# A change to a kernel

A Trainium2 kernel in Tile. Each change is traced through the code before it is run; then its result is given, and at the end why.

## The inputs

From the reference program:

~~~python
D_MODEL = 1024
BATCH = 1
SEQ = 1024
DEPTH = 1
PLE_DIM = 256
EXPAND = 2
D_MIX = EXPAND * D_MODEL
D_HGRN = D_MIX // 2
D_FOX = D_MIX - D_HGRN
HGRN_HEAD_DIM = 128
HGRN_HEADS = D_HGRN // HGRN_HEAD_DIM
FOX_HEAD_DIM = 64
FOX_HEADS = D_FOX // FOX_HEAD_DIM
HGRN_CHUNK = 32
FOX_BLOCK = 128
NORM_EPS = 1e-6
D_IN = 4 * D_HGRN + 4 * D_FOX + FOX_HEADS
SPLIT_POINTS = tuple(D_HGRN * j for j in range(1, 5)) + tuple(4 * D_HGRN + D_FOX * j for j in range(1, 5))
DEPTH_2 = 2
GRID_W = 64
CTX_LEN = 256
N_MIXERS = 2
HEAD_DIM = 64
N_HEADS = D_MODEL // HEAD_DIM
A_KV_HEADS = 4
A_GROUPS = N_HEADS // A_KV_HEADS
A_WINDOW = 128
A_BLOCK = 128
A_INNER = N_HEADS * HEAD_DIM
A_KV_DIM = A_KV_HEADS * HEAD_DIM
A_IN_DIM = 2 * A_INNER + 2 * A_KV_DIM
B_KH_MAX = 8
B_KW = 16
B_QW = 16
B_REG_W = 2 * B_KW
B_INNER = N_HEADS * HEAD_DIM
B_IN_DIM = 4 * B_INNER
ROPE_BASE = 10000.0
LN_EPS = 1e-5
NEG_INF = -1e30
DEEPNORM_ALPHA = (2.0 * DEPTH_2) ** 0.25
N_LAYERS_B = DEPTH_2 // 2
def setup_inputs(seed=0):
    out = dict(first_inputs(seed))
    for name, value in second_inputs(seed + 1).items():
        if name != "x":
            out[name + "_2"] = value
    return out
def setup_inputs(seed=0):
    import zlib
    import numpy as np
    out = dict(_drawn_inputs(seed))
    spreads = {}
    factors = {'b_ada_2': 8.0, 'a_sink_2': 45.56, 'b_rel_bias_2': 4.457, 'ctx_2': 2.828}
    for name, (base, spread) in spreads.items():
        noise = np.random.default_rng([zlib.crc32(name.encode()), seed]).standard_normal(out[name].shape)
        drawn = base * np.exp(spread * noise) if base else spread * noise
        out[name] = __import__('jax').numpy.asarray(drawn.astype(out[name].dtype))
    for name, factor in factors.items():
        out[name] = (out[name] * factor).astype(out[name].dtype)
    return out
~~~

## The kernel

This version passes the check below. Parts that the changes do not touch are left out, as marked.

~~~python
from contextlib import ExitStack
import numpy as np
import concourse.bass as bass
import concourse.tile as tile
from concourse import mybir
from concourse.masks import make_identity
F32 = mybir.dt.float32
F32R = mybir.dt.float32r
BF16 = mybir.dt.bfloat16
I32 = mybir.dt.int32
U32 = mybir.dt.uint32
AF = mybir.ActivationFunctionType
# ... lines 13 to 16 left out
P = 128
BIG = 3.0e38
# ... lines 19 to 21 left out
class Item:
    __slots__ = ("cost", "fn", "w")
    def __init__(self, cost, fn, w=None):
        self.cost, self.fn, self.w = cost, fn, w
def merge(main, fill, span=1.0):
    tm = max(1.0, sum(x.cost for x in main) * span)
    tf = sum(x.cost for x in fill)
    out, i, done, acc = [], 0, 0.0, 0.0
    for it in main:
        while i < len(fill) and done + 0.5 * fill[i].cost <= tf * min(1.0, acc / tm):
            out.append(fill[i])
            done += fill[i].cost
            i += 1
        out.append(it)
        acc += it.cost
    return out + fill[i:]
def mix(items, extra, first=2, step=3):
    out = list(items)
    for x, it in enumerate(extra):
        out.insert(min(first + x * (step + 1), len(out)), it)
    return out
class Kern:
    def __init__(self, tc, ctx, a, out):
        self.tc, self.nc, self.a, self.out = tc, tc.nc, a, out
        nc = self.nc
        self.const = ctx.enter_context(tc.tile_pool(name="const", bufs=1))
        self.wp = ctx.enter_context(tc.tile_pool(name="w", bufs=2))
# ... lines 49 to 55 stand in the diff
                      ("vh_d", [1024, 1024]), ("vx_d", [1024, 1024]),
                      ("gate_d", [4, 1024]), ("h_d", [1024, 1024]), ("y2_d", [8, P, 1280]), ("h2_d", [1024, 1024]),
                      ("hc2_d", [256, 1024]), ("v_d", [1280, 1024]), ("y3_d", [8, P, 1024]),
                      ("rp_d", [16, 23, 64]), ("t_d", [16, 3, 16, 736])):
            setattr(self, n, self.dram.tile(sh, F32, name=n, tag=n))
    def run(self, items):
        ws = [it.w for it in items if isinstance(it.w, tuple)]
# ... lines 63 to 65 left out
        def load_to(k, must=False):
            nonlocal n_load
            while n_load <= min(k, len(ws) - 1):
                src, c0, ncol, k0, nk = ws[n_load][:5]
# ... lines 70 to 73 left out
                raw = self.wp.tile([P, nk, ncol], F32, name="raw", tag="raw", bufs=RAW_BUFS)
                self.nc.sync.dma_start(
                    out=raw, in_=src[k0 * P:(k0 + nk) * P, c0:c0 + ncol].rearrange("(k p) c -> p k c", p=P))
                W[n_load] = raw
                n_load += 1
        def hi_to(k):
            nonlocal n_hi
            while n_hi <= min(k, n_load - 1):
# ... lines 82 to 87 left out
        def split_to(k):
            nonlocal n_split
            hi_to(k)
            while n_split <= min(k, n_load - 1):
                if ws[n_split][5] == "split":
                    raw, hi = W[n_split]
                    lo = self.wp.tile(list(raw.shape), F32R, name="wlo", tag="wlo")
                    self.split_lo(raw, hi, lo)
# ... lines 96 to 106 stand in the diff
            load_to(idx, idx)
            load_to(idx + 1, idx)
            split_to(idx)
            hold = len(it.w) > 6 and it.w[6] == "hold"
            if not hold:
                hi_to(idx + 1)
                if it.cost > 1400:
                    split_to(idx + 1)
            it.fn(W.pop(idx))
# ... lines 116 to 119 left out
    def bank(self, tag, shape):
        return self.ps.tile(shape, F32, name=tag, tag=tag, bufs=self.BANKS[tag])
    def drip(self, n=99):
# ... lines 123 to 128 stand in the diff
        i1 = pool.tile([P, n], I32, name=tag + "i", tag=tag + "i")
        V = nc.vector
        ops = [lambda: V.tensor_scalar(out=m, in0=x, scalar1=mean, scalar2=eps, op0=ALU.mult, op1=ALU.add),
               lambda: V.tensor_scalar(out=i1, in0=m.bitcast(I32), scalar1=1, scalar2=None,
                                       op0=ALU.logical_shift_right),
               lambda: V.tensor_scalar(out=y.bitcast(I32), in0=i1, scalar1=-1.0, scalar2=float(0x5F3759DF),
                                       op0=ALU.mult, op1=ALU.add)]
        for _ in range(3):
            ops += [lambda: V.tensor_tensor(out=w, in0=y, in1=y, op=ALU.mult),
                    lambda: V.scalar_tensor_tensor(out=w, in0=w, scalar=-0.5, in1=m, op0=ALU.mult, op1=ALU.mult),
                    lambda: V.scalar_tensor_tensor(out=y, in0=w, scalar=1.5, in1=y, op0=ALU.add, op1=ALU.mult)]
        self.drops += ops
        if not later:
# ... lines 142 to 146 left out
    def split_hi(self, x, hi, eng="pool"):
        if eng == "pool":
            self.nc.gpsimd.tensor_scalar(out=hi, in0=x, scalar1=1.0, scalar2=0.0, op0=ALU.mult, op1=ALU.add)
# ... lines 150 to 158 left out
    def mm3(self, ps, pairs, first=True, last=True):
# ... lines 160 to 166 left out
        return [[self.up.tile(list(shape), F32R, name=f"u{p}{q}", tag=f"u{p}{q}") for q in range(4)] for p in "hl"]
    def ctx_u(self, pool):
        return [pool.tile([P, 8, 256], F32R, name=f"uc{p}", tag=f"uc{p}") for p in "hl"]
# ... lines 170 to 173 left out
    def proj(self, src, c0, chunks, evac, tag="pz"):
        st = {}
        out = []
        for ci, (t0, n) in enumerate(chunks):
            for part in range(4):
                def fn(w=None, ci=ci, t0=t0, n=n, part=part):
# ... lines 180 to 191 left out
    def stream(self, src, c0, nk, xT, toks, consume, alloc=None):
        st = {}
        out = []
        for k0 in range(0, nk, 2):
            for x, t in enumerate(toks):
                def fn(w=None, k0=k0, x=x, t=t):
# ... lines 198 to 215 left out
    def phase_f(self):
# ... lines 217 to 219 left out
        (sb, s1, sm), close = self.pools(("fs", 2), ("fc", 1), ("fm", 2))
        nw = s1.tile([P, 8], F32, name="nw", tag="nw")
# ... lines 222 to 232 left out
        def norm(ts):
            ss = sm.tile([P, 4], F32, name="ss", tag="ss")
            for j, t in enumerate(ts):
                sq = s1.tile([P, 1024], BF16, name="sq", tag="sq", bufs=2)
                nc.scalar.activation(out=sq, in_=xs[t], func=AF.Square, accum_out=ss[:, j:j + 1])
            n = len(ts)
            r = self.rsqrt(sm, ss[:, 0:n], n, 1.0 / 1024, 1e-6, f"n{n}r")
            for j, t in enumerate(ts):
                x = xs[t]
                if j % 2 == 0:
                    nc.vector.tensor_scalar_mul(out=x, in0=x, scalar1=r[:, j:j + 1])
                else:
                    nc.scalar.activation(out=x, in_=x, func=AF.Copy, scale=r[:, j:j + 1])
# ... lines 246 to 259 left out
        def f_head(h):
            pend = []
# ... lines 262 to 266 left out
            def post():
# ... lines 268 to 270 left out
                for pz, e, t0 in pend:
                    lf = sb.tile([P, 512], F32, name="lf", tag=f"lf{t0}")
                    kk = sb.tile([P, 512], F32, name="kk", tag=f"kk{t0}")
# ... lines 274 to 318 left out
        def values(c0, dst, th, ch):
            def consume(t, acc):
                vs = sb.tile([P, 512], F32, name="vs", tag="vs")
# ... lines 322 to 342 left out
        items = [Item(0, start), Item(0, lambda: norm((0, 1))), Item(0, None, "next"),
                 Item(0, lambda: norm((2, 3))), Item(0, lambda: load_x((4, 5, 6, 7)))]
        items += [Item(436, lambda k=k: transp(0, k)) for k in range(8)]
        items += vals[0][:2] + [Item(0, lambda: norm((4, 5, 6, 7))), Item(0, load_small)]
        items += merge(vals[0][2:], [Item(436, lambda k=k: transp(1, k)) for k in range(8)], 0.8)
        items.append(Item(0, lower))
# ... lines 349 to 354 left out
        for part in order:
# ... lines 356 to 359 left out
            post = nxt
            if part is order[0]:
# ... lines 362 to 368 stand in the diff
        w_in = a["w_in"][0]
        d = {}
        def start():
            (sb, s1), d["close"] = self.pools(("hs", 2), ("h1", 1))
# ... lines 373 to 384 left out
            at, kl = [], []
            for i in range(2):
                at.append(s1.tile([P, 4, P], F32, name="at", tag=f"at{i}"))
                kl.append({64: s1.tile([P, 4, 64], F32, name="kl64", tag=f"kl64_{i}")})
                for h in (32, 16, 8, 4, 2):
                    kl[i][h] = s1.tile([P, 512], F32, name=f"kl{h}", tag=f"kl{h}_{i}")
# ... lines 391 to 400 left out
                t = d["sb"].tile([P, 4, 192], F32, name="qq", tag=f"qq{t0}")
# ... lines 402 to 407 left out
                t = d["sb"].tile([P, 512], F32, name="sg", tag=f"sg{t0}")
# ... lines 409 to 427 left out
        for i, (g, n) in enumerate(seq):
# ... lines 429 to 439 left out
            def fn(g=g, n=n, todo=tuple(todo), extra=tuple(extra)):
# ... lines 441 to 450 left out
            main[slot].append(Item(costs[n], fn))
        items = [Item(0, start), Item(0, lambda: load_v(0)), Item(0, groups[0]["load"])]
# ... lines 453 to 455 left out
        items.append(Item(0, lambda: clear(1)))
        for h in range(8):
# ... lines 458 to 461 left out
                    ada.insert(3 * x, Item(0, lambda: self.drip(4)))
                main[h][-1:-1] = ada
# ... lines 464 to 470 stand in the diff
        h, hf = divmod(g, 2)
        sl = slice(hf * 512, (hf + 1) * 512)
        s = d["g"][g] if "g" in d and g in d["g"] else {}
        c4 = lambda t: t.rearrange("p (c t) -> p c t", c=4)
        def load():
            sb = d["sb"]
            for n, src in (("lf", self.lf_d), ("kk", self.kk_d)):
                s[n] = sb.tile([P, 512], F32, name=n, tag=n)
                nc.sync.dma_start(out=s[n], in_=src[h, :, sl])
        def prep_st():
            sb = d["sb"]
            s["b128"] = sb.tile([P, 512], F32, name="b128", tag="b128", bufs=1)
            s["b32"] = sb.tile([P, 512], F32, name="b32", tag="b32", bufs=1)
            for c in (P, 32):
                nc.vector.tensor_tensor_scan(out=s[f"b{c}"], data0=d["rs"][c], data1=s["lf"], initial=0.0,
                                             op0=ALU.mult, op1=ALU.add)
            b4 = c4(s["b128"])
            ke = s["ke"] = sb.tile([P, 4, P], F32, name="ke", tag="ke", bufs=1)
            nc.vector.tensor_tensor(out=ke, in0=b4[:, :, 127:128].to_broadcast([P, 4, P]), in1=b4, op=ALU.subtract)
            nc.scalar.activation(out=ke, in_=ke, func=AF.Exp)
            nc.gpsimd.tensor_tensor(out=ke, in0=ke, in1=c4(s["kk"]), op=ALU.mult)
        def prep_level(lv):
            sb = d["sb"]
            kl = d["kl"][g % 2]
# ... lines 495 to 543 left out
            Ss = d["sb"].tile([P, 4, P], F32, name="Ss", tag="Ss")
# ... lines 545 to 555 left out
        def level(lv):
            kl, at = d["kl"][g % 2], d["at"][g % 2]
# ... lines 558 to 588 left out
        def out():
# ... lines 590 to 599 left out
            sq = sb.tile([P, 4, P], BF16, name="sq", tag="sq", bufs=1)
# ... lines 601 to 603 left out
            on = s["on"] = sb.tile([P, 4, P], F32, name="on", tag="on", bufs=1)
            def scale():
                for c in range(4):
                    nc.scalar.activation(out=on[:, c, :], in_=o[:, c, :], func=AF.Copy, scale=r[:, c:c + 1])
            self.drops.append(scale)
        def out_t():
            ot = self.bank("tr", [P, 4, P])
            for c in range(4):
                nc.tensor.transpose(ot[:, c, :], s["on"][:, c, :], self.ident)
            y = d["sb"].tile([P, 512], F32, name="y", tag="y")
            nc.vector.scalar_tensor_tensor(out=y, in0=ot.rearrange("p c t -> p (c t)"), scalar=d["gnh"][:, h:h + 1],
                                           in1=d["sg"][g], op0=ALU.mult, op1=ALU.mult)
            nc.sync.dma_start(out=self.y_d[h, :, sl], in_=y)
            s.clear()
        prep = {"ST1": prep_st, "L1": prep_l1}
        pe = {"ST1": st1, "ST2": st2, "L1": level1, "O": out, "OT": out_t}
        for lv in (64, 32, 16, 8, 4, 2):
# ... lines 621 to 648 stand in the diff
    def soft(self, sb, L, parts, init, extra=0):
        nc = self.nc
        m = sb.tile([P, 2], F32, name="m", tag="m", bufs=4)
        n = 0
        for i, (S, b, w) in enumerate(parts):
            nc.vector.tensor_tensor_reduce(out=L[:, n:n + w], in0=S, in1=b, scale=-1.0, scalar=init,
                                           op0=ALU.add, op1=ALU.min, accum_out=m[:, i:i + 1])
            init = m[:, i:i + 1]
            n += w
# ... lines 658 to 674 stand in the diff
            tr = self.bank("tr", [P, 4, P])
            for k in range(c):
                nc.tensor.transpose(tr[:, k, :], Ls[i][:, (k0 + k) * P:(k0 + k + 1) * P], self.ident)
            nc.scalar.activation(out=pTs[i][:, k0:k0 + c, :], in_=tr[:, 0:c, :], func=AF.Copy)
            if k0 + c == u["nk"]:
                Ls.pop(i)
        def pv(p):
            a, b = units[2 * p], units[2 * p + 1]
            ov = a["out"]()
            for x in range(a["nk"]):
                for e, u in enumerate((a, b)):
                    nc.tensor.matmul(out=ov[64 * e:64 * e + 64], lhsT=u["vs"](x), rhs=pTs[2 * p + e][:, x, :],
                                     start=(x == 0), stop=(x == a["nk"] - 1))
            pTs.pop(2 * p)
            pTs.pop(2 * p + 1)
            if finish[p]:
                finish[p]()
        for s in range(n + 3):
            items = segs[min(s, n - 1) // seg]
            if 0 <= s - 2 < n:
                for k0 in range(0, units[s - 2]["nk"], 4):
# ... lines 696 to 699 left out
            if s >= 4 and s % 2 == 0 or s == n + 2:
# ... lines 701 to 703 left out
                if p * 2 + 1 < n:
                    items.append(Item(276 * units[2 * p]["nk"], lambda p=p: pv(p)))
        return segs
    def phase_x(self):
# ... lines 708 to 712 left out
        def start():
            (sb, s1), d["close"] = self.pools(("xs", 2), ("x1", 1))
# ... lines 715 to 719 left out
        def load(j):
            sb = d["sb"]
            d["V"][j] = sb.tile([P, 8, P], F32, name="V", tag="V")
            nc.sync.dma_start(out=d["V"][j], in_=self.vx_d[:, j * P:(j + 1) * P].rearrange("(t p) c -> p t c", p=P))
            d["fb"][j] = [sb.tile([P, 1024], F32, name=f"fb{i}", tag=f"fb{i}") for i in range(2)]
# ... lines 725 to 744 stand in the diff
                t = d["sb"].tile([P, 512], F32, name="sg", tag="sg", bufs=3)
                self.silu_gate(pz, t)
                d["sg"][j, t0 // 512] = t
            return evac
        def unit(j, qb, i):
            nk = qb + 1
            hf, qq = divmod(qb, 4)
            def score():
                kh, kl = d["k"][j]
                fb = d["fb"][j][i]
                st = d["q"][j, hf][i][:, qq * P:(qq + 1) * P]
                parts = []
                for c0 in range(0, nk * P, 512):
                    n = min(512, nk * P - c0)
                    last = c0 + n == nk * P
                    S = self.bank("S", [P, 512])
                    self.scores(S[:, 0:n], st, (kh[i][:, c0:c0 + n], kl[i][:, c0:c0 + n]), not last)
                    if last:
# ... lines 763 to 770 stand in the diff
                return d["ov"][:, qq, :]
            return {"score": score, "nk": nk, "width": 8, "out": out, "cost": 110 * nk + 120,
                    "vs": lambda x: d["V"][j][:, x, 64 * i:64 * i + 64]}
        def finish(j, hf):
            def fn():
                y = d["sg"][j, hf]
                nc.vector.scalar_tensor_tensor(out=y, in0=d["ov"].rearrange("p c t -> p (c t)"), scalar=0.5,
                                               in1=d["sg"][j, hf], op0=ALU.mult, op1=ALU.mult)
                nc.sync.dma_start(out=self.y_d[8 + j, :, hf * 512:(hf + 1) * 512], in_=y)
                if j == 7:
                    self.y_done.add(hf)
            return fn
        half = CHUNKS[:2]
        rhalf = half[::-1]
        items = [Item(0, None, "next"), Item(0, start), Item(0, lambda: load(0))]
# ... lines 786 to 788 left out
        units, fin = [], []
        for j in range(8):
            for qb in (7, 6, 5, 4, 3, 2, 1, 0):
                units += [unit(j, qb, i) for i in range(2)]
                fin.append(finish(j, qb // 4) if qb % 4 == 0 else None)
        for j, main in enumerate(self.attend(units, fin, 16)):
            fill = self.proj(w_in, 7168 + j * P, rhalf, g_evac(j)) if j else []
            if j < 7:
                fill += self.proj(w_in, 5120 + (j + 1) * P, half, k_evac(j + 1))
                fill.append(Item(0, lambda j=j: load(j + 1)))
# ... lines 799 to 802 left out
                items += merge(main, fill, 0.95)
            else:
# ... lines 805 to 811 stand in the diff
        def fn(raw, g):
            if g == 0:
                self.Y[th] = [[None] * 4, [None] * 4]
            if g % 2 == 0:
                for p in range(2):
                    self.Y[th][p][g // 2] = self.up.tile([P, 4, 512], F32R, name=f"u{'hl'[p]}{g // 2}",
                                                     tag=f"u{'hl'[p]}{g // 2}")
            s = slice(g % 2 * 2, g % 2 * 2 + 2)
            self.split(raw, *(self.Y[th][p][g // 2][:, s, :] for p in range(2)), "act")
        return [Item(1, lambda raw, g=g: fn(raw, g), (src, th * 512, 512, 2 * g, 2, "raw",
                                                      lambda g=g: g < 7 or th in self.y_done))
                for g in range(8)]
    def ada_setup(self):
        nc, a, cp = self.nc, self.a, self.const
        self.mod = [cp.tile([P, 24, 2], F32, name=f"mod{l}", tag=f"mod{l}") for l in range(2)]
# ... lines 827 to 875 left out
        tmp = sb.tile([P, n], F32, name="tmp", tag="tmp", bufs=2)
# ... lines 877 to 880 left out
    def mod_items(self, l, r, hs, t0, pool):
        nc = self.nc
        def fn(k):
# ... lines 884 to 890 left out
    def phase_o(self):
        nc, a = self.nc, self.a
        d = {}
        def start():
# ... lines 895 to 900 left out
            d["fn"] = s1.tile([P, 1024], F32, name="fn", tag="fn")
# ... lines 902 to 904 left out
            pr = d["sb"].tile([P, 4, 256], F32, name="pr", tag="pr", bufs=1)
# ... lines 906 to 914 left out
        def w_out(th, ch):
# ... lines 916 to 921 left out
            it = self.stream(a["w_out"][0], ch * 512, 16,
# ... lines 923 to 934 left out
        def gate(th, ch):
            gs = {}
            def consume(t, acc):
                g = gs[t] = d["sb"].tile([P, 512], F32, name="g", tag="g", bufs=4)
                nc.scalar.activation(out=g, in_=acc, func=AF.Tanh, scale=0.5)
            it = self.stream(a["w_ple_gate"][0], ch * 512, 8,
# ... lines 941 to 953 left out
        def norm(th):
            st = {}
            def square(t):
                sb = d["sb"]
                if t == 0:
                    st["ss"] = sb.tile([P, 4], F32, name="ss", tag="ss")
                sq = sb.tile([P, 1024], BF16, name="sq", tag="sq", bufs=1)
                nc.scalar.activation(out=sq, in_=d["h1"][th][t], func=AF.Square, accum_out=st["ss"][:, t:t + 1])
            def root(x):
                if x == 0:
                    st["r"] = self.rsqrt(d["sb"], st["ss"], 4, 1.0 / 1024, 1e-6, "or", True)
                self.drip(2 if x < 5 else 99)
            def scale(t):
                h = d["h1"][th][t]
                nc.vector.scalar_tensor_tensor(out=h, in0=h, scalar=st["r"][:, t:t + 1], in1=d["fn"], op0=ALU.mult,
                                               op1=ALU.mult)
                r0 = th * 512 + t * P
                nc.sync.dma_start(out=self.h_d[r0:r0 + P, :], in_=h)
            return [Item(1, lambda t=t: square(t)) for t in range(4)] + [Item(1, lambda x=x: root(x))
                                                                        for x in range(6)] + [
                Item(1, lambda t=t: scale(t)) for t in range(4)]
        def new_u():
            self.U = self.new_u()
        def mod(th):
            return self.mod_items(0, 0, lambda: d["h1"][th], th * 512, lambda: d["sb"])
# ... lines 979 to 984 left out
        items = [Item(0, start), Item(0, lambda: load_p(1))]
        o11, y0 = w_out(1, 1), self.load_y(0)
# ... lines 987 to 991 left out
        items += merge(w_out(0, 1), t_h(1) + [Item(0, lambda: load_p(0))], 0.6)
        items += s10 + s11[:4] + [p10] + s11[4:] + [Item(0, new_u)]
# ... lines 994 to 1000 stand in the diff
        d = {"q": {}, "k": {}, "sg": {}}
        def start():
            (uc,), d["close_u"] = self.pools(("auc", 1),)
            self.UC = self.ctx_u(uc)
            (s1, sb), d["close"] = self.pools(("a1", 1), ("as", 2))
            self.asb = d["sb"] = sb
            for n, src, w in (("cos", a["c_cos"], 1024), ("sin", a["c_sin"], 1024), ("wm", a["c_win"], 384),
                              ("sk", a["a_sink_2"].to_broadcast([P, 16]), 16)):
                d[n] = s1.tile([P, w], F32, name=n, tag=n)
                nc.sync.dma_start(out=d[n], in_=src)
            zr = s1.tile([P, 1], F32, name="zr", tag="zr")
            nc.vector.memset(zr, 0.0)
            d["zr"] = zr.to_broadcast([P, 256])
            nc.vector.tensor_scalar_mul(out=d["sk"], in0=d["sk"], scalar1=-1.0)
        def ctx_mod(k0):
            def fn(raw):
# ... lines 1017 to 1023 left out
        def values(toks):
            st = {}
            def fn(x, w=None):
# ... lines 1027 to 1037 left out
                if y:
                    nc.scalar.activation(out=self.VA[:, t - 1:t + 1, :],
                                         in_=st["pz"].rearrange("p (t c) -> p t c", t=2), func=AF.Copy)
            out = [Item(0, lambda w: fn(0, w), (w_in, 1280, 256, 0, 4, "split")),
                   Item(2600, lambda w: fn(0, w), (w_in, 1280, 256, 4, 4, "split", "hold"))]
            return out + [Item(2600, lambda x=x: fn(x)) for x in range(1, len(toks))]
        def rope(pz, t0):
            sb = d["sb"]
            t1 = sb.tile([P, 512], F32, name="t1", tag="t1", bufs=1)
            t2 = sb.tile([P, 512], F32, name="t2", tag="t2", bufs=1)
            nc.vector.tensor_tensor(out=t1, in0=pz, in1=d["cos"][:, t0:t0 + 512], op=ALU.mult)
            nc.vector.stream_shuffle(out=t2, in_=pz, mask=[(i + 16) % 32 for i in range(32)])
# ... lines 1050 to 1068 stand in the diff
                t = d["sb"].tile([P, n], F32, name="sg", tag="sg", bufs=3)
                self.silu_gate(pz, t)
                d["sg"][i, t0] = t
            return evac
        def unit(i, qb, e):
            kv = i // 2
            win = [k for k in (qb - 1, qb, qb + 1) if 0 <= k < 8] if qb < 8 else []
            nw = len(win) * P
            kbs = win + [8, 9]
            hd = 2 * i + e
            def score():
                k = [d["k"][kv // 2][p][kv % 2] for p in range(2)]
                st = d["q"][i, qb // 4][e][:, qb % 4 * P:(qb % 4 + 1) * P]
                parts = []
                if nw:
                    S = self.bank("S", [P, nw])
                    c0 = win[0] * P
                    self.scores(S, st, [x[:, c0:c0 + nw] for x in k])
                    moff = (win[0] - (qb - 1)) * P
                    parts.append((S, d["wm"][:, moff:moff + nw], nw))
                S = self.bank("S", [P, 256])
# ... lines 1090 to 1099 stand in the diff
                    d["ov"] = self.bank("ov", [P, 4, P])
                return d["ov"][:, qq, :]
            return {"score": score, "nk": len(kbs), "width": 5, "out": out, "cost": 120 * len(kbs),
                    "vs": lambda x: self.VA[:, kbs[x], kv * 64:kv * 64 + 64]}
        def finish(i, t0, n):
            def fn():
                y = d["sg"][i, t0]
                nc.vector.scalar_tensor_tensor(out=y, in0=d["ov"][:, 0:n // P, :].rearrange("p c t -> p (c t)"),
                                               scalar=0.5, in1=d["sg"][i, t0], op0=ALU.mult, op1=ALU.mult)
                nc.sync.dma_start(out=self.y2_d[i, :, t0:t0 + n], in_=y)
                if i == 7:
                    self.y_done.add(("a", t0))
            return fn
        vals = values((4, 5, 6, 7))
        items = merge(vals, norm, 0.8) + mod1 + close_o + [Item(0, start)]
# ... lines 1115 to 1118 left out
        units, fin = [], []
        for i in range(8):
            for qb in range(10):
                units += [unit(i, qb, e) for e in range(2)]
                fin.append(finish(i, (qb // 4) * 512, 512 if qb < 8 else 256) if qb in (3, 7, 9) else None)
        for i, main in enumerate(self.attend(units, fin, 20)):
# ... lines 1125 to 1131 left out
            if i < 7:
                items += merge(main, fill, 0.95)
            else:
# ... lines 1135 to 1141 stand in the diff
        sl = slice(ch * 512, (ch + 1) * 512)
        tm = sb.tile([P, 512], F32, name="tm", tag="tm")
        nc.vector.tensor_tensor(out=tm, in0=acc, in1=gate[:, sl], op=ALU.mult)
        nc.vector.scalar_tensor_tensor(out=h[:, sl], in0=h[:, sl], scalar=ALPHA, in1=tm, op0=ALU.mult, op1=ALU.add)
# ... lines 1146 to 1183 left out
    def phase_ln0(self):
# ... lines 1185 to 1202 left out
        def load_y(g):
            c0, nt = G[g][:2]
            n = nt * P
            def fn(raw, kg):
                if kg == 0:
                    d["y"][g] = [[], []]
                    for p in range(2):
                        for q in range(2):
                            t = f"u{'hl'[p]}{q}" if g == 0 else f"y{p}{q}"
                            d["y"][g][p].append((self.up if g == 0 else d["s1"]).tile(
                                [P, 4, 512], F32R, name=t, tag=t))
                x = kg % 2 * 2
                yh, yl = (d["y"][g][p][kg // 2][:, x:x + 2, 0:n] for p in range(2))
                self.split(raw, yh, yl, "act")
            return [Item(1, lambda raw, kg=kg: fn(raw, kg),
                         (y2, c0, n, 2 * kg, 2, "raw", lambda: ("a", c0) in self.y_done)) for kg in range(4)]
# ... lines 1219 to 1229 left out
        def norm(g):
            c0, nt, res, dst, gr = G[g]
            def store(t, h):
                if dst is not None:
                    r0 = c0 + t * P
                    nc.sync.dma_start(out=dst[r0:r0 + P, :], in_=h)
            return self.ln_norm(lambda: (d["sb"], d["h"][g], d["lg"], d["lb"]), store)(nt)
# ... lines 1237 to 1241 left out
        def mod(g):
            return self.mod_items(1, G[g][4], lambda: d["h"][g], G[g][0], lambda: d["sb"])
        items = [Item(0, start)] + loads(0) + merge(out(0, 0), load_y(1)) + out(0, 1)
        o10, o11 = out(1, 0), out(1, 1)
        items += loads(1) + merge(o10, norm(0) + [Item(1, new_u)]) + merge(o11, mod(0) + load_y(2))
# ... lines 1247 to 1253 stand in the diff
        w_in = a["b_w_in_2"][0]
        CS = (0, 8, 24, 32)
        CT = (0, 1, 1, 2)
        d = {"q": {}, "k": {}, "sg": {}, "V": {}, "bt": {}}
        def start():
            (s1, sb), d["close"] = self.pools(("b1", 1), ("bs", 2))
# ... lines 1260 to 1264 left out
            zr = s1.tile([P, 1], F32, name="zr", tag="zr")
            nc.vector.memset(zr, 0.0)
            d["zr"] = zr.to_broadcast([P, 256])
        def values(toks, ch):
            def consume(t, acc):
                vs = self.lsb.tile([P, 512], F32, name="vs", tag="tm")
                nc.scalar.activation(out=vs, in_=acc, func=AF.Copy)
                nc.sync.dma_start(out=self.v_d[t * P:(t + 1) * P, ch * 512:(ch + 1) * 512], in_=vs)
            return self.stream(w_in, 2048 + ch * 512, 8, lambda k, t: self.ucols(k, t * P, P), toks, consume)
        def load_v(i):
            src = self.v_d[0:1024, i * P:(i + 1) * P].rearrange("(r c) d -> r c d", c=64)
            def load(x):
# ... lines 1277 to 1282 left out
                else:
                    rc, c = divmod(x, 4)
                    nc.sync.dma_start(out=V[:, x, :], in_=src[4 * rc:4 * rc + 4, CS[c]:CS[c] + 32, :])
            return [Item(1, lambda x=x: load(x)) for x in range(17)]
# ... lines 1287 to 1303 stand in the diff
                t = d["sb"].tile([P, 512], F32, name="sg", tag="sg", bufs=2)
                self.silu_gate(pz, t)
                d["sg"][i, t0 // 512] = t
            return evac
        def bias(i, rg, e, ct):
            b = d["sb"].tile([P, 384], F32, name="bt", tag=f"bt{e}")
            o = ((2 * i + e) * 3 + ct) * 16 * 736 + (4 - 4 * rg) * 32
# ... lines 1311 to 1313 left out
            nc.gpsimd.tensor_tensor(out=bv, in0=bv, op=ALU.add,
                                    in1=d["mr"][:, rg, :].rearrange("p (r o) -> p r o", o=1).to_broadcast([P, 12, 32]))
            nc.gpsimd.tensor_tensor(out=bv, in0=bv, op=ALU.add,
                                    in1=d["mc"][:, ct, :].rearrange("p (o c) -> p o c", o=1).to_broadcast([P, 12, 32]))
            d["bt"][i, rg, e, ct] = b
        order = [(i, rg, ct, e) for i in range(8) for rg in range(2) for ct in range(3) for e in range(2)]
        def unit(i, rg, cb, e):
            ct = CT[cb]
            def score():
                x = order.index((i, rg, ct, e))
                for y in order[x:x + 3]:
                    key = (y[0], y[1], y[3], y[2])
                    if key not in d["bt"]:
                        bias(*key)
                k = [d["k"][i][p][e] for p in range(2)]
                st = d["q"][i, rg][e][:, cb, :]
                S1 = self.bank("S", [P, 384])
                self.scores(S1.rearrange("p (r c) -> p r c", c=32), st,
                            [x[:, 0:1024].rearrange("p (r c) -> p r c", c=64)
                             [:, 4 * rg:4 * rg + 12, CS[cb]:CS[cb] + 32] for x in k])
# ... lines 1334 to 1341 stand in the diff
                return d["ov"][:, cb, :]
            vt = [(rg + x) * 4 + cb for x in range(3)] + [16, 17]
            return {"score": score, "nk": 5, "width": 5, "out": out, "cost": 600,
                    "vs": lambda x: d["V"][i][:, vt[x], 64 * e:64 * e + 64]}
        def finish(i, rg):
            def fn():
                y = sg = d["sg"][i, rg]
                for q in range(8):
                    nc.vector.scalar_tensor_tensor(
                        out=y[:, q * 64:(q + 1) * 64].rearrange("p (b c) -> p b c", b=4),
                        in0=d["ov"][:, :, (7 - q) * 16:(8 - q) * 16], scalar=0.5,
                        in1=sg[:, q * 64:(q + 1) * 64].rearrange("p (b c) -> p b c", b=4), op0=ALU.mult,
                        op1=ALU.mult)
                nc.sync.dma_start(out=self.y3_d[i, :, rg * 512:(rg + 1) * 512], in_=y)
                if i == 7:
                    self.y_done.add(("b", rg))
            return fn
        half = CHUNKS[:2]
        items = merge(values(range(0, 4), 0), mod1) + merge(values(range(0, 4), 1), norm2 + mod2)
# ... lines 1361 to 1365 left out
        units, fin = [], []
        for i in range(8):
            for rg in range(2):
                for cb in range(4):
                    units += [unit(i, rg, cb, e) for e in range(2)]
                    fin.append(finish(i, rg) if cb == 3 else None)
        for i, main in enumerate(self.attend(units, fin, 16)):
            fill = self.proj(w_in, 3072 + i * P, half, g_evac(i)) if i else []
            if i < 7:
                fill += self.proj(w_in, 1024 + (i + 1) * P, CHUNKS, k_evac(i + 1))
                fill += self.proj(w_in, (i + 1) * P, half, q_evac(i + 1))
                for x, it in enumerate(load_v(i + 1)):
                    fill.insert(4 + 2 * x, it)
            if i < 7:
# ... lines 1380 to 1386 stand in the diff
        d = {}
        def start():
            (sb, s1), d["close"] = self.pools(("ls1", 2), ("l11", 1))
            d.update(sb=sb, s1=s1, y={}, h={})
# ... lines 1391 to 1399 left out
        def load_h(t):
            d["h"][t] = d["sb"].tile([P, 1024], F32, name="h", tag="h", bufs=3)
# ... lines 1402 to 1414 left out
        def norm(t):
            return self.ln_norm(lambda: (d["sb"], [d["h"][t]], d["lg"], d["lb"]), lambda _, h: store(t, h))(1)
        wload = [Item(0, new_w)]
        for ch in range(2):
            for k0 in range(0, 8, 2):
                wload.append(Item(0, lambda raw, ch=ch, k0=k0: keep(raw, ch, k0), (wsrc, ch * 512, 512, k0, 2, "raw")))
        items = [Item(0, start), Item(0, lambda: load_h(0))]
        prev = []
        for t in range(8):
            if t < 7:
                items.append(Item(0, lambda t=t: load_h(t + 1)))
            items.append(Item(1400, lambda y, t=t: first(t, y),
                              (y3, t * P, P, 0, 8, "split", lambda t=t: ("b", t // 4) in self.y_done)))
            items += prev
# ... lines 1429 to 1435 stand in the diff
            o, norm_o, mod_o, close_o = self.phase_o()
            y_a, ln, mod1, norm2, mod2, close_l, close_u = self.phase_ln0()
            items += o + self.phase_a(norm_o, mod_o, close_o, y_a)
            wload, ln1 = self.phase_ln1()
            items += ln + self.phase_b(mod1, norm2, mod2, close_l, close_u, wload) + ln1
            self.run(items)
def consts():
# ... lines 1443 to 1448 left out
    for i, h in enumerate((32, 16, 8, 4, 2, 1)):
# ... lines 1450 to 1497 left out
~~~

## The check

Each version is built for the chip and then run in the instruction-level simulator with its race detector on. The run must end, and the outputs must be finite and agree with the reference within bounds. A version can fail by a data race, a semaphore race, a deadlock, NaN or inf, wrong values, a read of memory that it has not written, or a refusal by the build. The simulator fills memory that was never written with NaN and refuses most reads of bytes that still belong to an earlier tile. Tile gives a tile its slot at its first write; tiles of one tag take their slots in the order in which the code first writes them, while other ready work may be reordered; a deadlock over slots is found when the kernel is built.

## Change 1, to the kernel above

~~~diff
--- before.py
+++ after.py
@@ -49,7 +49,7 @@
         self.up = ctx.enter_context(tc.tile_pool(name="u", bufs=1))
         self.ps = ctx.enter_context(tc.tile_pool(name="ps", bufs=1, space=PSUM))
         self.dram = ctx.enter_context(tc.tile_pool(name="dram", bufs=1, space=DRAM))
-        self.drops = []
+        self.drops, self.later = [], []
         self.ident = self.const.tile([P, P], F32, name="ident", tag="ident")
         make_identity(nc, self.ident)
         for n, sh in (("lf_d", [8, P, 1024]), ("kk_d", [8, P, 1024]), ("fsum", [16, 1024]), ("y_d", [16, P, 1024]),
@@ -96,11 +96,12 @@
                     W[n_split] = (hi, lo)
                 n_split += 1
         for it in items:
+            self.tick(it)
             if it.w == "next":
                 load_to(idx + 2)
                 split_to(idx + 1)
                 continue
-            if it.w is None:
+            if it.w in (None, "flush"):
                 it.fn()
                 continue
             idx += 1
@@ -123,6 +124,14 @@
         while self.drops and n:
             self.drops.pop(0)()
             n -= 1
+    def after(self, n, fn):
+        self.later.append([n, fn])
+    def tick(self, it):
+        flush = it.w == "flush"
+        for x in self.later:
+            x[0] -= it.cost > 100
+        while self.later and (flush or self.later[0][0] < 0):
+            self.later.pop(0)[1]()
     def rsqrt(self, pool, x, n, mean, eps, tag, later=False):
         nc = self.nc
         m, y, w = (pool.tile([P, n], F32, name=tag + c, tag=tag + c) for c in "myw")
@@ -362,7 +371,7 @@
                 items += [Item(0, fox_setup), Item(0, bias_pad)]
             if part is order[4]:
                 items.append(Item(0, self.ada_setup))
-        items.append(Item(0, close))
+        items.append(Item(0, close, "flush"))
         return items
     def phase_h(self):
         nc, a = self.nc, self.a
@@ -464,7 +473,7 @@
             if h < 7:
                 fill = fill + self.proj(w_in, (h + 1) * P, CHUNKS[:2], q_evac(h + 1))
             items += merge(main[h], fill, 0.93 if h < 7 else 0.6)
-        items.append(Item(0, lambda: d["close"]()))
+        items.append(Item(0, lambda: d["close"](), "flush"))
         return items
     def hgrn_group(self, d, g):
         nc = self.nc
@@ -621,28 +630,47 @@
             prep[f"L{lv}"] = lambda lv=lv: prep_level(lv)
             pe[f"L{lv}"] = lambda lv=lv: level(lv)
         return {"load": load, "prep": prep, "pe": pe, "q0": prep_q0}
-    def split_k(self, src, kh, kl, sl):
+    def split_k(self, src, kh, kl, sl, done, lag=0):
         nc = self.nc
-        for e in range(2):
-            r = slice(64 * e, 64 * e + 64)
-            nc.scalar.activation(out=kh[e][r, sl], in_=src[r], func=AF.Copy)
-            nc.vector.tensor_tensor(out=kl[e][r, sl], in0=src[r], in1=kh[e][r, sl].bitcast(F32), op=ALU.subtract)
+        rows = [slice(64 * e, 64 * e + 64) for e in range(2)]
+        def low():
+            for e, r in enumerate(rows):
+                nc.vector.tensor_tensor(out=kl[e][r, sl], in0=src[r], in1=kh[e][r, sl].bitcast(F32),
+                                        op=ALU.subtract)
+            self.dup_k(kh, kl, sl)
+            done()
+        def high():
+            for e, r in enumerate(rows):
+                nc.scalar.activation(out=kh[e][r, sl], in_=src[r], func=AF.Copy)
+            self.after(1, low)
+        if lag:
+            self.after(lag, high)
+        else:
+            high()
     def dup_k(self, kh, kl, sl):
         for e in range(2):
             r, ro = slice(64 * e, 64 * e + 64), slice(64 - 64 * e, 128 - 64 * e)
             for t in (kh[e], kl[e]):
                 self.nc.sync.dma_start(out=t[ro, sl].bitcast(F32), in_=t[r, sl].bitcast(F32))
-    def split_q(self, src, qs, views=((lambda t: t, lambda t: t),)):
+    def split_q(self, src, qs, done, views=((lambda t: t, lambda t: t),), lag=0):
         nc = self.nc
-        for e in range(2):
-            r = slice(64 * e, 64 * e + 64)
-            for vs, vd in views:
-                nc.scalar.activation(out=vd(qs[e][r]), in_=vs(src[r]), func=AF.Copy, scale=0.125)
-        for e in range(2):
-            r, ro = slice(64 * e, 64 * e + 64), slice(64 - 64 * e, 128 - 64 * e)
-            for vs, vd in views:
-                nc.vector.scalar_tensor_tensor(out=vd(qs[e][ro]), in0=vs(src[r]), scalar=0.125,
-                                               in1=vd(qs[e][r]).bitcast(F32), op0=ALU.mult, op1=ALU.subtract)
+        def low():
+            for e in range(2):
+                r, ro = slice(64 * e, 64 * e + 64), slice(64 - 64 * e, 128 - 64 * e)
+                for vs, vd in views:
+                    nc.vector.scalar_tensor_tensor(out=vd(qs[e][ro]), in0=vs(src[r]), scalar=0.125,
+                                                   in1=vd(qs[e][r]).bitcast(F32), op0=ALU.mult, op1=ALU.subtract)
+            done()
+        def high():
+            for e in range(2):
+                r = slice(64 * e, 64 * e + 64)
+                for vs, vd in views:
+                    nc.scalar.activation(out=vd(qs[e][r]), in_=vs(src[r]), func=AF.Copy, scale=0.125)
+            self.after(1, low)
+        if lag:
+            self.after(lag, high)
+        else:
+            high()
     def scores(self, S, q, ks, stop=True):
         for i, k in enumerate(ks):
             self.nc.tensor.matmul(out=S, lhsT=q, rhs=k, start=(i == 0), stop=(stop and i == 1))
@@ -658,17 +686,27 @@
         l = sb.tile([P, 1], F32, name="l", tag="l", bufs=4)
         nc.scalar.activation(out=L[:, 0:n + extra], in_=L[:, 0:n + extra], func=AF.Exp, scale=-1.0, bias=init,
                              accum_out=l)
-        nc.vector.reciprocal(out=l, in_=l)
-        nc.vector.tensor_scalar_mul(out=L[:, 0:n], in0=L[:, 0:n], scalar1=l)
+        def finish():
+            nc.vector.reciprocal(out=l, in_=l)
+            nc.vector.tensor_scalar_mul(out=L[:, 0:n], in0=L[:, 0:n], scalar1=l)
+        return finish
     def attend(self, units, finish, seg):
         nc = self.nc
         n = len(units)
         Ls, pTs = {}, {}
         segs = [[] for _ in range(n // seg)]
+        pend = []
+        def scale():
+            while pend:
+                pend.pop()()
         def score(i):
-            Ls[i] = units[i]["score"]()
+            Ls[i], fin = units[i]["score"]()
+            scale()
+            pend.append(fin)
         def transp(i, k0):
             u = units[i]
+            if i == n - 1:
+                scale()
             if k0 == 0:
                 pTs[i] = self.asb.tile([P, u["width"], P], F32, name="pT", tag="pT", bufs=3)
             c = min(4, u["nk"] - k0)
@@ -725,20 +763,19 @@
             for i in range(2):
                 nc.sync.dma_start(out=d["fb"][j][i],
                                   in_=self.fsum[2 * j + i:2 * j + i + 1, :].to_broadcast([P, 1024]))
+        kk = {}
         def k_evac(j):
             def evac(pz, t0, n):
                 sb = d["sb"]
                 if t0 == 0:
-                    d["k"][j] = [[sb.tile([P, 1024], F32R, name=f"k{p}{i}", tag=f"k{p}{i}") for i in range(2)]
-                                 for p in "hl"]
-                self.split_k(pz, *d["k"][j], slice(t0, t0 + n))
-                self.dup_k(*d["k"][j], slice(t0, t0 + n))
+                    kk[j] = [[sb.tile([P, 1024], F32R, name=f"k{p}{i}", tag=f"k{p}{i}") for i in range(2)]
+                             for p in "hl"]
+                self.split_k(pz, *kk[j], slice(t0, t0 + n), lambda: d["k"].update({j: kk[j]}) if t0 else None)
             return evac
         def q_evac(j):
             def evac(pz, t0, n):
                 q = [d["sb"].tile([P, 512], F32R, name=f"q{i}", tag=f"q{i}", bufs=3) for i in range(2)]
-                self.split_q(pz, q)
-                d["q"][j, t0 // 512] = q
+                self.split_q(pz, q, lambda: d["q"].update({(j, t0 // 512): q}))
             return evac
         def g_evac(j):
             def evac(pz, t0, n):
@@ -763,8 +800,7 @@
                         nc.tensor.matmul(out=S[:, n - P:n], lhsT=d["ib"], rhs=d["cm"], start=False, stop=True)
                     parts.append((S[:, 0:n], fb[:, c0:c0 + n], n))
                 L = d["sb"].tile([P, 1024], F32, name="L", tag="L")
-                self.soft(d["sb"], L, parts, BIG)
-                return L
+                return L, self.soft(d["sb"], L, parts, BIG)
             def out():
                 if qq == 3:
                     d["ov"] = self.bank("ov", [P, 4, P])
@@ -805,7 +841,7 @@
                 yl = self.load_y(1)
                 n = len(main) * 45 // 100
                 items += merge(main[:n], fill) + merge(main[n:], yl[:7], 0.9) + yl[7:]
-        items.append(Item(0, lambda: d["close"]()))
+        items.append(Item(0, lambda: d["close"](), "flush"))
         return items
     def load_y(self, th):
         src = self.y_d.rearrange("k p t -> (k p) t")
@@ -994,7 +1030,7 @@
         th0, tp0 = t_h(0), t_p(0)
         items += th0[:4] + [p11] + tp0 + th0[4:]
         items += merge(s00, norm(1)) + merge(s01[:4] + [p00] + s01[4:], mod(1), 0.9) + [p01]
-        return items, norm(0), mod(0), [Item(0, lambda: d["close"]())]
+        return items, norm(0), mod(0), [Item(0, lambda: d["close"](), "flush")]
     def phase_a(self, norm, mod1, close_o, y_load):
         nc, a = self.nc, self.a
         w_in = a["a_w_in_2"][0]
@@ -1050,19 +1086,22 @@
             nc.gpsimd.tensor_tensor(out=t2, in0=t2, in1=d["sin"][:, t0:t0 + 512], op=ALU.mult)
             nc.gpsimd.tensor_tensor(out=t1, in0=t1, in1=t2, op=ALU.add)
             return t1
+        kk = {}
         def k_evac(kp):
             def evac(pz, t0, n):
                 if t0 == 0:
-                    d["k"][kp] = [[d["sb"].tile([P, 1280], F32R, name=f"k{p}{e}", tag=f"k{p}{e}", bufs=1 + e)
-                                   for e in range(2)] for p in "hl"]
-                self.split_k(rope(pz, t0) if t0 < 1024 else pz, *d["k"][kp], slice(t0, t0 + n))
-                self.dup_k(*d["k"][kp], slice(t0, t0 + n))
+                    kk[kp] = [[d["sb"].tile([P, 1280], F32R, name=f"k{p}{e}", tag=f"k{p}{e}", bufs=1 + e)
+                               for e in range(2)] for p in "hl"]
+                rot = t0 < 1024
+                self.split_k(rope(pz, t0) if rot else pz, *kk[kp], slice(t0, t0 + n),
+                             lambda: None if rot else d["k"].update({kp: kk[kp]}), 2 if rot else 0)
             return evac
         def q_evac(i):
             def evac(pz, t0, n):
-                q = d["q"][i, t0 // 512] = [d["sb"].tile([P, 512], F32R, name=f"q{e}", tag=f"q{e}", bufs=4)
-                                            for e in range(2)]
-                self.split_q(rope(pz, t0) if t0 < 1024 else pz, q, ((lambda t: t, lambda t: t[:, 0:n]),))
+                q = [d["sb"].tile([P, 512], F32R, name=f"q{e}", tag=f"q{e}", bufs=4) for e in range(2)]
+                rot = t0 < 1024
+                self.split_q(rope(pz, t0) if rot else pz, q, lambda: d["q"].update({(i, t0 // 512): q}),
+                             ((lambda t: t, lambda t: t[:, 0:n]),), 2 if rot else 0)
             return evac
         def g_evac(i):
             def evac(pz, t0, n):
@@ -1090,10 +1129,8 @@
                 self.scores(S, st, [x[:, 1024:1280] for x in k])
                 parts.append((S, d["zr"], 256))
                 L = d["sb"].tile([P, 641], F32, name="L", tag="L")
-                nc.gpsimd.tensor_scalar(out=L[:, nw + 256:nw + 257], in0=d["sk"][:, hd:hd + 1], scalar1=1.0,
-                                        scalar2=0.0, op0=ALU.mult, op1=ALU.add)
-                self.soft(d["sb"], L, parts, d["sk"][:, hd:hd + 1], 1)
-                return L
+                nc.vector.tensor_copy(out=L[:, nw + 256:nw + 257], in_=d["sk"][:, hd:hd + 1])
+                return L, self.soft(d["sb"], L, parts, d["sk"][:, hd:hd + 1], 1)
             def out():
                 qq = qb % 4
                 if qq == 0:
@@ -1135,7 +1172,7 @@
                 ada = [x for c in range(16, 24) for x in self.ada_items(1, c)]
                 n, m = len(main) * 45 // 100, len(main) * 70 // 100
                 items += merge(main[:n], fill) + merge(main[n:m], ada[:8]) + merge(main[m:], y_load + ada[8:])
-        items += [Item(0, lambda: d["close"]()), Item(0, lambda: d["close_u"]()), Item(0, lambda: self.close_va())]
+        items += [Item(0, lambda: d["close"](), "flush"), Item(0, lambda: d["close_u"]()), Item(0, lambda: self.close_va())]
         return items
     def ln_half(self, sb, h, acc, ch, gate):
         nc = self.nc
@@ -1247,7 +1284,7 @@
         items += loads(2)
         n1 = norm(1)
         items += merge(out(2, 0), n1[:10]) + merge(out(2, 1), n1[10:])
-        return (load_y(0), items, mod(1), norm(2), mod(2), [Item(0, lambda: d["close"]())],
+        return (load_y(0), items, mod(1), norm(2), mod(2), [Item(0, lambda: d["close"](), "flush")],
                 [Item(0, lambda: d["close_u"]())])
     def phase_b(self, mod1, norm2, mod2, close_l, close_u, wload):
         nc, a = self.nc, self.a
@@ -1287,17 +1324,17 @@
         def q_evac(i):
             def evac(pz, t0, n):
                 q = [d["sb"].tile([P, 4, P], F32R, name=f"q{e}", tag=f"q{e}", bufs=3) for e in range(2)]
-                self.split_q(pz, q, [(lambda t, y=y: t[:, y * 64:(y + 1) * 64].rearrange("p (b c) -> p b c", b=4),
+                self.split_q(pz, q, lambda: d["q"].update({(i, t0 // 512): q}), [(lambda t, y=y: t[:, y * 64:(y + 1) * 64].rearrange("p (b c) -> p b c", b=4),
                                       lambda t, y=y: t[:, :, (7 - y) * 16:(8 - y) * 16]) for y in range(8)])
-                d["q"][i, t0 // 512] = q
             return evac
+        kk = {}
         def k_evac(i):
             def evac(pz, t0, n):
                 if t0 == 0:
-                    d["k"][i] = [[d["sb"].tile([P, 1280], F32R, name=f"k{p}{e}", tag=f"k{p}{e}") for e in range(2)]
-                                 for p in "hl"]
-                self.split_k(pz, *d["k"][i], slice(t0, t0 + n))
-                self.dup_k(*d["k"][i], slice(t0, t0 + n))
+                    kk[i] = [[d["sb"].tile([P, 1280], F32R, name=f"k{p}{e}", tag=f"k{p}{e}") for e in range(2)]
+                             for p in "hl"]
+                self.split_k(pz, *kk[i], slice(t0, t0 + n),
+                             lambda: d["k"].update({i: kk[i]}) if t0 == 1024 else None)
             return evac
         def g_evac(i):
             def evac(pz, t0, n):
@@ -1334,8 +1371,7 @@
                 S2 = self.bank("S", [P, 256])
                 self.scores(S2, st, [x[:, 1024:1280] for x in k])
                 L = d["sb"].tile([P, 640], F32, name="L", tag="L")
-                self.soft(d["sb"], L, ((S1, d["bt"][i, rg, e, ct], 384), (S2, d["zr"], 256)), BIG)
-                return L
+                return L, self.soft(d["sb"], L, ((S1, d["bt"][i, rg, e, ct], 384), (S2, d["zr"], 256)), BIG)
             def out():
                 if cb == 0:
                     d["ov"] = self.bank("ov", [P, 4, P])
@@ -1380,7 +1416,7 @@
                 items += merge(main, fill, 0.95)
             else:
                 items += merge(main, fill + wload, 0.95)
-        return items + [Item(0, lambda: d["close"]())] + close_u
+        return items + [Item(0, lambda: d["close"](), "flush")] + close_u
     def phase_ln1(self):
         nc, a = self.nc, self.a
         wsrc = a["b_w_out_2"][0]
@@ -1429,7 +1465,7 @@
             items.append(Item(5200, lambda t=t: out(t, 1)))
             prev = norm(t)
         items += prev
-        return wload, items + [Item(0, lambda: d["close"]())]
+        return wload, items + [Item(0, lambda: d["close"](), "flush")]
     def build(self):
         with self.tc.manual_schedule():
             items = self.phase_f() + self.phase_h() + self.phase_x()
~~~

### Trace

1. Hunks in order.
- `__init__`: adds the list `self.later`.
- `run`: calls `self.tick(it)` before every item; "flush" items run like `None` items.
- `after` and `tick`: a FIFO of delayed closures. Only items with cost above 100 count down.
- Phase closes get the "flush" mark.
- `split_k`, `split_q`: split into `high` (ScalarE) and `low` (VectorE). `dup_k` moves into `low`, and `done` publishes the tiles. An optional `lag` delays `high`.
- `soft` returns `finish` (reciprocal and scaling of `L`). `attend` emits it in the following score.
- Phases x, a, b: `d["k"]` and `d["q"]` are filled by `done`. Phase a passes lag 2 for rotated chunks.
- Phase a: the sink column of `L` is written by `nc.vector.tensor_copy` instead of gpsimd.

2. Counter arithmetic. `tick` does `x[0] -= it.cost > 100`, then pops while `self.later[0][0] < 0`. For `after(1, low)` made in item i, the tick of costly item i+1 gives 0 and that of i+2 gives -1, so `low` is emitted before item i+2. For `after(2, high)`: i+1 gives 1, i+2 gives 0, i+3 gives -1, so `high` is emitted before item i+3. It appends `[1, low]` after the decrement loop. The while test sees 1 and stops. Item i+4 gives 0 and i+5 gives -1. A rotated chunk's `low` is therefore emitted before costly item i+5, not i+4.

3. Flush. Does a flush leave a `low` behind? The while loop tests `flush or ...` on every pass, so a popped `high` appends `low` and that is popped too. `tick(it)` precedes `it.fn()`, so the closures run while the pool is open. `it.w in (None, "flush")` is false for a tuple. The flush hunks hold.

4. `attend`. `score(i)` emits soft(i), then `scale()` for i-1. Transposes of unit s-2 occur in step s. With s=2, unit 0 was scaled within score(1), which belongs to step 1. In the middle, unit 50 is scaled in score(51) and transposed in step 52. The last, unit n-1, has no later score; `if i == n - 1: scale()` comes ahead of its first transpose. Does `L` with two slots jam? soft(s) needs the slot of s-2, whose scaling was already emitted in score(s-1); the step's transposes are appended by the printed loop before the left-out lines. The tile `l` has four slots and at most two are live. No cycle is seen.

5. Sink column. `tensor_copy` takes a [P,1] fp32 SBUF input to fp32 SBUF output, legal on VectorE. It copies the already negated `sk`. The Exp over `n + extra` reads columns 0 to nw+256, and the reduces write the first n. All bytes are written, at most 641 columns.

6. Operands of `low`. In `split_k`, `src[r]` and `kh[e][r, sl]` start on the same partition (0 or 64). In `split_q`, both inputs start at r and only the output is at ro. At most one input is in PSUM. Start quadrants agree, which meets the hang rule for two SBUF inputs that the Trainium skill gives on its VectorE perf modes page. `dup_k` follows the writes in the code, so Tile adds the waits for its DMA reads.

7. Publication. Phase x: k chunks 0 and 512, and `if t0` publishes at 512. Unit qb=7 reads `d["q"][j, 1]`, and `rhalf` projects 512 first, leaving four further items for `low`. Phase b publishes k at 1024, followed by eight q items in the printed fill. Phase a publishes at the unrotated chunk; FIFO order keeps the earlier lows ahead of it. The first projections of each phase are left out, so their order cannot be confirmed, but in the printed fills a reader is far away.

8. PSUM `pz`. In phases x and b, `low` reads `pz` before item i+2, so the bank is held one costly item longer. The next chunk would take another bank if `BANKS["pz"]` is at least 2. That value is left out. A third chunk begins at i+5 when undiluted, after `low`. Nothing printed shows a jam here.

9. The rope temporary. `rope` allocates `t1 = sb.tile([P, 512], F32, name="t1", tag="t1", bufs=1)` and returns it as `src`. Before the change both readers were emitted within the same evac. Now `high` and `low` hold it across items. How many costly items separate two rope calls? `proj` makes `for part in range(4)` items per chunk, each with about a quarter of a 512-column split projection, far above 100. With nothing costly merged in, evacs are four items apart.
- Item i: rope(0) writes t1 (A); `after(2, high)`.
- Item i+3 tick: `high`(A) emitted; `low` queued with 1.
- Item i+4 tick: the counter becomes 0. Its fn runs the 512 evac, and `nc.vector.tensor_tensor(out=t1, in0=pz, ...)` first-writes t1 (B) in the single slot.
- Item i+5 tick: `low`(A) emitted, reading A on VectorE.

B's write needs A's release, and A's release needs `low`(A), which stands behind B's write on VectorE. VectorE's queue is strict FIFO according to the Trainium skill's PSUM page. That is a cycle.

10. Does merging dilute it? In the steady part of phase a, a segment has 20 scores, at least 20 transpose items and ten pv items, against roughly 24 to 36 fill items. One to three costly main items fall between parts, so five ticks pass before the next rope. It closes there. The i=0 projections must be finished before `score(0)`, hence they stand ahead of `attend`, in left-out lines. No attention work exists to merge with them. Merged norm items mostly cost 0 or 1 in the printed style and would not count. An unseen merge with `values` items (2600) would add ticks and save it.

11. Could reordering rescue it? `build` uses `self.tc.manual_schedule()`, and the code places its work by hand. Under a scheduler free to move ready work, `low`(A) could pass B's blocked write, since it needs only A and `high`(A). In kept order it cannot. The printed lines do not settle this.

12. Weighing. Scaling, flush, publication and operand checks hold. The one serious exposure is the single-slot `t1` kept alive for five costly items against a four-item chunk spacing in the opening projections of phase a. If it bites, the build reports a slot deadlock before any value is computed. The remaining doubt is the left-out opening lines and the scheduling mode. The forecast is a deadlock, with moderate confidence.

Verdict before the run: it deadlocks (chance of passing: 42 in 100).

### Result

The version deadlocked.

~~~text
DeadlockException: Deadlock detected!
Tile t1_13802 (needed by I-13804, InstTensorTensor from kernel.py::1084) is waiting for a slot of tag 't1' (without tag= or offset=, a tile's tag is its name) of pool 'as' (bufs=1); all of that tag's slots are held by t1_13769.
Tile tmp_13831 (needed by I-13832, InstActivation from kernel.py::913) is waiting for a slot of tag 'tmp' (without tag= or offset=, a tile's tag is its name) of pool 'as' (bufs=2); all of that tag's slots are held by tmp_13817, tmp_13824.
Tile tr_13846 (needed by I-13847, InstMatmult from kernel.py::1056) is waiting for a slot of tag 'tr' (without tag= or offset=, a tile's tag is its name) of pool 'ps' (bufs=2); all of that tag's slots are held by tr_13828, tr_13835.
If the tiles on a line above must be live at the same time, raise bufs= for their tag or give some of them another tag.
  line 1530, in kernel: with tile.TileContext(nc) as tc, ExitStack() as ctx:
~~~

## Trying a fix

Step 9 found this fault: `t1_13802`, wanted by `I-13804` (line 1084, in `rope`), waits for `t1_13769` in the single slot of pool `as`, whose `low` is emitted at item i+5. A lag of 1 emits it in the tick of i+4, before that item's `rope`.

~~~diff
--- before.py
+++ after.py
@@ -1095,5 +1095,5 @@
                 rot = t0 < 1024
                 self.split_k(rope(pz, t0) if rot else pz, *kk[kp], slice(t0, t0 + n),
-                             lambda: None if rot else d["k"].update({kp: kk[kp]}), 2 if rot else 0)
+                             lambda: None if rot else d["k"].update({kp: kk[kp]}), 1 if rot else 0)
             return evac
         def q_evac(i):
@@ -1102,5 +1102,5 @@
                 rot = t0 < 1024
                 self.split_q(rope(pz, t0) if rot else pz, q, lambda: d["q"].update({(i, t0 // 512): q}),
-                             ((lambda t: t, lambda t: t[:, 0:n]),), 2 if rot else 0)
+                             ((lambda t: t, lambda t: t[:, 0:n]),), 1 if rot else 0)
             return evac
         def g_evac(i):
~~~

With lag 1, `high` comes in the tick of i+2 and `low` in that of i+4, ahead of the next `t1` write. No tile grows, so the space total stays. The exact fit rests on four costly items between rotated chunks, likely from the four parts of `proj`; a cheaper item there would jam again. A second fault may also have been hidden, in publication or in PSUM slots. A pass is more likely than not. Chance of passing: 80 in 100.

The patched version passed the check.

The run confirms that a lag of 1 in `k_evac` and `q_evac` of phase a ends the deadlock and that no second fault stood behind it; it was not run on a chip. The patch cures the fault for the check, giving up one costly item of delay for rotated chunks. No tick is spare: `low` and the next `rope` share item i+4. The four parts of `proj` are printed, but their costs and the order of the opening items of phase a are in left-out lines; the forecast says only "likely". Neither hunk was tested alone.

## Why change 1 failed

The rule follows from the message and the code's `bufs=1`: no reader of the old `t1` may stand behind the next first write of that tag, on the same in-order queue or through a chain of waits. Here `low` and that write are both on VectorE, and `low` came second. The waits on `tmp` and `tr` are likely queued behind the one on `t1`. The original kernel was protected because `split_k` and `split_q` emitted both reads inside the same evac.

On a chip. The build stops while the instructions are being ordered, so no program exists and nothing reaches a chip.

The trace in hindsight. The forecast was right, and step 9 decided it, using the countdown of step 2. The result settles the doubt of step 10, since nothing costly beyond the parts of `proj` separated the two ropes, and that of step 11, since no reordering rescued the build. Step 10 rested on left-out lines for the opening projections and for its "24 to 36 fill items"; step 11 left the effect of `manual_schedule` open. Steps 4, 7 and 8 also leaned on unprinted score placement, first projections and the bank count. The patched version shows that none of those stops the check. It leaves the countdown of phases x and b as it was, so it tests steps 7 and 8 there at the failing version's timing; in phase a the rotated closures run one costly item earlier. Step 7 also took `rhalf` for the order of the q projections of phase x, whose lines are left out; the printed use of `rhalf` is for the gate.

To carry over. When reads of a single-slot tile are deferred by a countdown of items, count the ticks of the whole chain, including a closure that queues another, and check at the tightest item spacing that no read waits behind the next first write of that tag, on its own engine's queue or through a chain of waits. Emitting every read before that write is the simple way to be sure of it.
